# A change to a kernel

A Trainium2 kernel in Tile for eight cores. Each change is traced through the code before it is run; then its result is given, and at the end why.

## The inputs

From the reference program:

~~~python
D_MODEL = 2048
BATCH = 1
SEQ = 256
DEPTH = 1
HEAD_DIM = 128
N_HEADS_MOBA = D_MODEL // (2 * HEAD_DIM)
N_HEADS_FOX = D_MODEL // (2 * HEAD_DIM)
MOBA_WIDTH = N_HEADS_MOBA * HEAD_DIM
FOX_WIDTH = N_HEADS_FOX * HEAD_DIM
MOBA_BLOCK = 256
MOBA_TOPK = 3
MOBA_Q_CHUNK = 64
FOX_Q_BLOCK = 128
D_FF = 4 * D_MODEL
RMS_EPS = 1e-6
IN_WIDTHS = (MOBA_WIDTH, MOBA_WIDTH, MOBA_WIDTH,
             FOX_WIDTH, FOX_WIDTH, FOX_WIDTH,
             N_HEADS_FOX,
             D_MODEL, D_MODEL)
D_IN = sum(IN_WIDTHS)
kernel_name = "moba_fox_gated_hybrid_layer"
_drawn_inputs = setup_float32
def setup_float32(seed: int = 0) -> dict:
    key = jax.random.key(0)
    ks = jax.random.split(key, 11)
    f32 = jnp.float32
    def normal(k, shape, scale):
        return jax.random.normal(k, shape, f32) * scale
    return {
        "x": normal(ks[0], (BATCH, SEQ, D_MODEL), 1.0),
        "norm_mix_g": 1.0 + normal(ks[1], (D_MODEL,), 0.02),
        "w_in": normal(ks[2], (D_MODEL, D_IN), D_MODEL ** -0.5),
        "b_forget": 2.0 + normal(ks[3], (N_HEADS_FOX,), 0.5),
        "w_proj_a": normal(ks[4], (MOBA_WIDTH, D_MODEL), MOBA_WIDTH ** -0.5),
        "w_proj_b": normal(ks[5], (FOX_WIDTH, D_MODEL), FOX_WIDTH ** -0.5),
        "w_out": normal(ks[6], (D_MODEL, D_MODEL), D_MODEL ** -0.5),
        "norm_mlp_g": 1.0 + normal(ks[7], (D_MODEL,), 0.02),
        "w_up": normal(ks[8], (D_MODEL, D_FF), D_MODEL ** -0.5),
        "w_down": normal(ks[9], (D_FF, D_MODEL), D_FF ** -0.5),
        "norm_final_g": 1.0 + normal(ks[10], (D_MODEL,), 0.02),
    }
def setup_float32(seed=0):
    import zlib
    import numpy as np
    out = dict(_drawn_inputs(seed))
    spreads = {}
    factors = {'norm_mix_g': 5.752, 'norm_mlp_g': 3.209, 'norm_final_g': 2.87}
    for name, (base, spread) in spreads.items():
        noise = np.random.default_rng([zlib.crc32(name.encode()), seed]).standard_normal(out[name].shape)
        drawn = base * np.exp(spread * noise) if base else spread * noise
        out[name] = __import__('jax').numpy.asarray(drawn.astype(out[name].dtype))
    for name, factor in factors.items():
        out[name] = (out[name] * factor).astype(out[name].dtype)
    return out
def setup_inputs():
    return {k: jnp.asarray(v).astype(jnp.bfloat16) for k, v in setup_float32(0).items()}
~~~

## The kernel

This version passes the check below.

~~~python
import numpy as np
import ml_dtypes
from concourse import mybir, bass
BF = mybir.dt.bfloat16
F32 = mybir.dt.float32
ALU = mybir.AluOpType
ACT = mybir.ActivationFunctionType
AX = mybir.AxisListType
D = 2048
KT = 16
EPS = 1e-6
SCALE = 128.0 ** -0.5
NEG = -1e30
ALL = ("core_a", "core_b", "hbm")
def input_shard_spec():
    return {
        "w_proj_a": (None, ALL),
        "w_proj_b": (None, ALL),
        "w_out": (None, ALL),
        "norm_mlp_g": (ALL,),
        "w_up": (None, ALL),
        "w_down": (ALL, None),
    }
def _consts():
    bf = ml_dtypes.bfloat16
    p = np.arange(128)
    ident = np.eye(128, dtype=np.float32)
    tri = (p[:, None] <= p[None, :]).astype(np.float32)
    mask = np.where(p[None, :] <= p[:, None], 0.0, NEG).astype(np.float32)
    base = np.zeros((128, 136), np.float32)
    base[p, 7 + (p % 16) * 8] = 1.0
    perm = np.zeros((128, 128), np.float32)
    perm[p, (p % 16) * 8 + p // 16] = 1.0
    grp = (p[:, None] // 8 == p[None, :] // 8).astype(np.float32)
    after = -(p[:, None] > p[None, :]).astype(np.float32)
    early = np.concatenate([ident, tri, after, mask], axis=1).astype(bf)
    late = np.concatenate([base, perm, grp], axis=1).astype(bf)
    par = np.zeros((8, 4), np.float32)
    for c in range(8):
        if c < 4:
            par[c, 0] = 2.0 ** -(2 * c + 1)
            par[c, 1] = 2.0 ** -(2 * c + 2)
        else:
            par[c, 2] = -1.0
            par[c, 3] = -1.0
    return early, late, par
def kernel(tc, ins, outs):
    nc = tc.nc
    x = ins["x"]
    w_in = ins["w_in"]
    out = outs[0]
    early_np, late_np, par_np = _consts()
    early_d = nc.inline_tensor(early_np, name="c_early")
    late_d = nc.inline_tensor(late_np, name="c_late")
    par_d = nc.inline_tensor(par_np, name="c_par")
    pid_sp = nc.sync.partition_id()
    V, S, T = nc.vector, nc.scalar, nc.tensor
    with (
        tc.sbuf_pool(name="w", bufs=1) as wp,
        tc.sbuf_pool(name="act", bufs=1) as ap,
        tc.sbuf_pool(name="tmp", bufs=2) as tp,
        tc.psum_pool(name="ps", bufs=8) as pp,
        tc.manual_schedule(engines={mybir.EngineType.PE, mybir.EngineType.DVE, mybir.EngineType.Activation, mybir.EngineType.SP}),
    ):
        def bank(name):
            return pp.tile([128, 512], F32, name=name, tag="ps")
        queued = []
        held = {}
        def wait_for(inst, name, why):
            tc.add_manual_dep(inst, name, mybir.DependencyInfo(mybir.DependencyClass.Sync, mybir.DependencyReason.DATA), reason=why)
        def mark(name, i):
            for inst in held.get(name, ()):
                wait_for(inst, i.ins.name, "exchange first")
        def load(dst, src, after=None):
            i = nc.sync.dma_start(out=dst, in_=src, allow_slow_non_contiguous=True)
            depth = 7 if len(queued) < 24 else 4
            if len(queued) >= depth:
                wait_for(i.ins, queued[-depth].name, "bounded load queue")
            if after:
                held.setdefault(after, []).append(i.ins)
            queued.append(i.ins)
        early = ap.tile([128, 512], BF, name="early")
        late = ap.tile([128, 392], BF, name="late")
        par = ap.tile([128, 4], F32, name="par")
        bfg = ap.tile([128, 2], BF, name="bfg")
        gst = ap.tile([128, 128], BF, name="gst")
        gst2 = ap.tile([2, 128], BF, name="gst2")
        g3 = ap.tile([128, 256], BF, name="g3")
        x_sb = ap.tile([128, 2, D], BF, name="x_sb")
        x_own = ap.tile([128, 2, 256], BF, name="x_own")
        xT = ap.tile([128, KT, 256], BF, name="xT")
        wq = wp.tile([128, KT, 770], BF, name="wq", tag="wA")
        wg = wp.tile([128, KT, 2, 256], BF, name="wg", tag="wB")
        wpa = wp.tile([128, 8, 256], BF, name="wpa")
        wpb = wp.tile([128, 8, 256], BF, name="wpb")
        wo = wp.tile([128, KT, 256], BF, name="wo")
        wu = wp.tile([128, KT, 1024], BF, name="wu")
        ident = early[:, 0:128]
        tri = early[:, 128:256]
        after = early[:, 256:384]
        mask = early[:, 384:512]
        perm = late[:, 136:264]
        nc.scalar.dma_start(out=early[:, 0:128], in_=early_d[:, 0:128])
        nc.scalar.dma_start(out=gst[0:16, :], in_=ins["norm_mix_g"][:].rearrange("(k p) -> k p", p=128))
        nc.scalar.preload_act_table_set("natural_log_exp_and_others")
        w3 = w_in[:, :].rearrange("(k p) n -> p k n", p=128)
        xv = x[0, :, :].rearrange("(h p) d -> p h d", p=128)
        qoff = pid_sp * 256 + (pid_sp // 4) * 2048
        def load_x(c):
            load(x_sb[:, :, c * 512:(c + 1) * 512], xv[:, :, c * 512:(c + 1) * 512])
        def load_w(c, js):
            ks = slice(4 * c, 4 * c + 4)
            for j in js:
                load(wq[:, ks, j * 256:(j + 1) * 256], w3[:, ks, bass.ds(qoff + j * 1024, 256)])
        load_x(0)
        load_w(0, (0, 1))
        load_x(1)
        load(wq[:, :, 768:770], w3[:, :, bass.ds(6144 + (pid_sp % 4) * 2, 2)])
        load_w(0, (2,))
        load_w(1, (0, 1))
        load_x(2)
        load_w(1, (2,))
        load_x(3)
        load_w(2, (0, 1, 2))
        load(early[:, 128:512], early_d[:, 128:512])
        load(par[:], par_d[bass.ds(pid_sp, 1), :].broadcast_to([128, 4]))
        load(bfg[:], ins["b_forget"][bass.ds((pid_sp % 4) * 2, 2)].unsqueeze(0).broadcast_to([128, 2]))
        load_w(3, (2, 0, 1))
        for j in range(2):
            for c in range(4):
                ks = slice(c * 4, c * 4 + 4)
                load(wg[:, ks, j, :], w3[:, ks, bass.ds(pid_sp * 256 + 6152 + j * 2048, 256)])
        for wt, nm in ((wpa, "w_proj_a"), (wpb, "w_proj_b")):
            for c in range(2):
                ks = slice(c * 4, c * 4 + 4)
                load(wt[:, ks, :], ins[nm][:, :].rearrange("(k p) n -> p k n", p=128)[:, ks, :])
        load(gst2[:], ins["norm_mlp_g"][:].rearrange("(k p) -> k p", p=128))
        load(x_own[:], xv[:, :, bass.ds(pid_sp * 256, 256)])
        for c in range(4):
            ks = slice(c * 4, c * 4 + 4)
            load(wo[:, ks, :], ins["w_out"][:, :].rearrange("(k p) n -> p k n", p=128)[:, ks, :],
                 after={0: "o_src0", 2: "o_src1"}.get(c))
        wu3 = ins["w_up"][:, :].rearrange("(k p) n -> p k n", p=128)
        for c in range(16):
            ks, fs = slice(c % 8 * 2, c % 8 * 2 + 2), slice(c // 8 * 512, c // 8 * 512 + 512)
            load(wu[:, ks, fs], wu3[:, ks, fs], after={1: "m_src0", 7: "x2_src0", 8: "x2_src1"}.get(c))
        load(late[:], late_d[:, :])
        load(g3[:], ins["norm_final_g"][:].rearrange("(j c) -> j c", c=256).unsqueeze(0).broadcast_to([16, 8, 256]))
        wd3 = ins["w_down"][:, :].rearrange("(k p) n -> p k n", p=128)
        wdA = wp.tile([128, 6, D], BF, name="wdA", tag="wA")
        wdB = wp.tile([128, 2, D], BF, name="wdB", tag="wB")
        wd = [wdA[:, f, :] for f in range(6)] + [wdB[:, f, :] for f in range(2)]
        for n in range(4):
            ns = slice(n * 512, n * 512 + 512)
            for c in range(0, 6, 2):
                load(wdA[:, c:c + 2, ns], wd3[:, c:c + 2, ns])
            load(wdB[:, :, ns], wd3[:, 6:8, ns])
        groups = [list(range(8))]
        o_src = [ap.tile([128, 256], BF, name=f"o_src{h}") for h in range(2)]
        o_all = [ap.tile([128, 8, 256], BF, name=f"o_all{h}") for h in range(2)]
        m_src = [ap.tile([128, 256], BF, name=f"m_src{h}") for h in range(2)]
        m_all = ap.tile([128, 8, 256], BF, name="m_all")
        m_half = [ap.tile([128, 8, 128], BF, name=f"m_half{t}") for t in range(2)]
        x2_src = [ap.tile([128, 256], BF, name=f"x2_src{h}") for h in range(2)]
        x2_all = [ap.tile([128, 8, 256], BF, name=f"x2_all{h}") for h in range(2)]
        xr_src = [ap.tile([128, 256], BF, name=f"xr_src{h}") for h in range(2)]
        xr_own = [ap.tile([128, 256], BF, name=f"xr_own{h}") for h in range(2)]
        rs_src = [[ap.tile([128, 512], BF, name=f"rs_src{h}{n}") for n in range(4)] for h in range(2)]
        rs_own = [[ap.tile([128, 512], BF, name=f"rs_own{h}{n}") for n in range(4)] for h in range(2)]
        f_src = [ap.tile([128, 256], BF, name=f"f_src{h}") for h in range(2)]
        f_all = [ap.tile([128, 8, 256], BF, name=f"f_all{h}") for h in range(2)]
        shared = o_all + [m_all] + m_half + x2_all + xr_own + rs_own[0] + rs_own[1] + f_all
        with (
            tc.collective(replica_groups=groups, shared_outs=[t[:] for t in shared], sems=24) as cc,
        ):
            sem_i = [0]
            def gather(dst, src):
                s = cc.sems[sem_i[0]]
                sem_i[0] += 1
                inc = cc.remote_dma_broadcast_einops(dst, src, remote_sem=s, repeat="R p f -> S p R f")
                cc.wait_inc(s, inc, acquire=[dst])
            def a2a(dst, src):
                s = cc.sems[sem_i[0]]
                sem_i[0] += 1
                inc = cc.remote_dma_broadcast_einops(dst, src, remote_sem=s, rearrange="R (S t) f -> S (R t) f")
                cc.wait_inc(s, inc, acquire=[dst])
            warm = ap.tile([128, 256], BF, name="warm")
            V.memset(warm[:], 1.0)
            epsb = ap.tile([128, 1], F32, name="epsb")
            V.memset(epsb[:], EPS)
            onesf = ap.tile([128, 128], F32, name="onesf")
            V.memset(onesf[:], 1.0)
            wps = bank("wps")
            for _ in range(10):
                T.matmul(wps[:, 0:256], lhsT=warm[:, 0:128], rhs=warm[:], start=True, stop=True)
            gT = ap.tile([128, 16], F32, name="gT")
            identf = ap.tile([128, 128], F32, name="identf")
            def gain_cols():
                gps = bank("gps")
                gpsb = gps[:].bitcast(BF)
                T.transpose(gpsb[:, 0:16], gst[0:16, :], early[0:16, 0:16])
                V.tensor_copy(gT[:], gpsb[:, 0:16])
            q_ps, k_ps = bank("q_ps"), bank("k_ps")
            v_ps = [bank("v_ps0"), bank("v_ps1")]
            ss = ap.tile([128, 2, 4], F32, name="ss")
            def x_chunk(c):
                for e in range(2):
                    tps = bank("tps")
                    tpsb = tps[:].bitcast(BF).rearrange("p (k t) -> p k t", t=256)
                    for k in range(2):
                        for h in range(2):
                            kk = c * 4 + e * 2 + k
                            T.transpose(tpsb[:, k, h * 128:(h + 1) * 128], x_sb[:, h, kk * 128:(kk + 1) * 128], ident)
                    if c == 0 and e == 0:
                        gain_cols()
                    for k in range(2):
                        kk = c * 4 + e * 2 + k
                        if e == 0:
                            V.tensor_scalar_mul(xT[:, kk, :], tpsb[:, k, :], gT[:, kk:kk + 1])
                        else:
                            S.activation(xT[:, kk, :], tpsb[:, k, :], ACT.Copy, scale=gT[:, kk:kk + 1])
                for h in range(2):
                    sq = tp.tile([128, 512], BF, name="sq")
                    S.activation(sq[:], x_sb[:, h, c * 512:(c + 1) * 512], ACT.Square, accum_out=ss[:, h, c:c + 1])
            def q_mm(kk, j):
                ps = (q_ps, k_ps)[j]
                for t in range(2):
                    o = j * 256 + t * 128
                    T.matmul(ps[:, t * 256:(t + 1) * 256], lhsT=wq[:, kk, o:o + 128], rhs=xT[:, kk, :],
                             start=kk == 0 and t == 0, stop=kk == KT - 1, skip_group_check=True)
            def v_mm(kk):
                for h in range(2):
                    T.matmul(v_ps[h][:, 0:258], lhsT=xT[:, kk, h * 128:(h + 1) * 128], rhs=wq[:, kk, 512:770],
                             start=kk == 0, stop=kk == KT - 1)
            def q_chunk(c):
                for j in range(2):
                    for kk in range(4 * c, 4 * c + 4):
                        q_mm(kk, j)
            def v_chunk(c):
                for kk in range(4 * c, 4 * c + 4):
                    v_mm(kk)
            x_chunk(0)
            q_chunk(0)
            x_chunk(1)
            V.tensor_copy(identf[:], ident)
            v_chunk(0)
            q_chunk(1)
            x_chunk(2)
            v_chunk(1)
            x_chunk(3)
            q_chunk(2)
            v_chunk(2)
            rstd = ap.tile([128, 2], F32, name="rstd")
            sst = ap.tile([128, 2], F32, name="sst")
            V.tensor_reduce(sst[:], ss[:], axis=AX.X, op=ALU.add)
            S.activation(rstd[:], sst[:], ACT.Ln, scale=1.0 / D, bias=epsb[:])
            S.activation(rstd[:], rstd[:], ACT.Exp, scale=-0.5)
            dg = ap.tile([128, 2, 128], F32, name="dg")
            for h in range(2):
                V.tensor_scalar(dg[:, h, :], identf[:], rstd[:, h:h + 1], SCALE ** 0.5, ALU.mult, ALU.mult)
            v_chunk(3)
            r_ps = bank("r_ps")
            T.matmul(r_ps[:, 0:256], lhsT=onesf[:], rhs=dg[:].rearrange("p a b -> p (a b)"), start=True, stop=True)
            rbc = ap.tile([128, 256], F32, name="rbc")
            V.tensor_copy(rbc[:], r_ps[:, 0:256])
            q_chunk(3)
            tg = [[ap.tile([128, 256], F32, name=f"tg{h}{j}") for j in range(2)] for h in range(2)]
            g_ps = {}
            def gate_steps():
                for j, h in ((0, 0), (1, 0), (0, 1), (1, 1)):
                    ps = bank("g_ps")
                    g_ps[j, h] = ps
                    for t in range(2):
                        for kk in range(KT):
                            T.matmul(ps[:, t * 128:(t + 1) * 128], lhsT=wg[:, kk, j, t * 128:(t + 1) * 128],
                                     rhs=xT[:, kk, h * 128:(h + 1) * 128], start=kk == 0, stop=kk == KT - 1)
                            yield
            steps = gate_steps()
            def fill(n):
                for _ in range(n):
                    next(steps, None)
            def gate_out(j, h):
                V.tensor_tensor(tg[h][j][:].rearrange("p (a b) -> p a b", b=128), g_ps[j, h][:, 0:256].rearrange("p (a b) -> p a b", b=128),
                                rbc[:, h * 128:(h + 1) * 128].unsqueeze(1).broadcast_to([128, 2, 128]), ALU.mult)
                S.activation(tg[h][j][:], tg[h][j][:], ACT.Tanh, scale=0.5 / SCALE ** 0.5)
            z = ap.tile([128, 2, 2], F32, name="z")
            vt = ap.tile([128, 2, 256], BF, name="vt")
            for h in range(2):
                V.scalar_tensor_tensor(z[:, h, :], v_ps[h][:, 256:258], rstd[:, h:h + 1], bfg[:], ALU.mult, ALU.add)
            za = ap.tile([128, 2, 2], F32, name="za")
            S.activation(za[:], z[:], ACT.Abs)
            S.activation(za[:], za[:], ACT.Exp, scale=-1.0)
            S.activation(za[:], za[:], ACT.Ln, bias=1.0)
            qT = ap.tile([128, 2, 2, 128], F32, name="qT")
            kT = ap.tile([128, 2, 2, 128], F32, name="kT")
            q4 = q_ps[:].rearrange("p (t h n) -> p t h n", t=2, h=2)
            k4 = k_ps[:].rearrange("p (t h n) -> p t h n", t=2, h=2)
            def evac(dst, src, h):
                V.tensor_tensor(dst[:, :, h, :], src[:, :, h, :],
                                rbc[:, h * 128:(h + 1) * 128].unsqueeze(1).broadcast_to([128, 2, 128]), ALU.mult)
            evac(qT, q4, 0)
            evac(qT, q4, 1)
            lf = ap.tile([128, 2, 2], F32, name="lf")
            V.scalar_tensor_tensor(lf[:], z[:], 0.0, za[:], ALU.min, ALU.subtract)
            V.tensor_tensor(lf[:], lf[:], par[:, 2:4].unsqueeze(1).broadcast_to([128, 2, 2]), ALU.mult)
            V.tensor_tensor(lf[:], lf[:], par[:, 0:2].unsqueeze(1).broadcast_to([128, 2, 2]), ALU.add)
            lfh = ap.tile([128, 2, 2], BF, name="lfh")
            lfl = ap.tile([128, 2, 2], BF, name="lfl")
            V.tensor_copy(lfh[:], lf[:])
            V.tensor_tensor(lfl[:], lf[:], lfh[:], ALU.subtract)
            for h in range(2):
                S.activation(vt[:, h, :], v_ps[h][:, 0:256], ACT.Copy, scale=rstd[:, h:h + 1])
            evac(kT, k4, 0)
            evac(kT, k4, 1)
            s_ps = [bank("s_ps0"), bank("s_ps1")]
            s3 = [s_ps[0][:, 0:256].rearrange("p (h j) -> p h j", h=2), s_ps[1][:].rearrange("p (h j) -> p h j", h=2)]
            pr = [ap.tile([128, 2, 256], BF, name=f"pr{h}") for h in range(2)]
            pT = [ap.tile([128, 2, 2, 128], BF, name=f"pT{h}") for h in range(2)]
            def bcast(t, h, hd):
                return t[:, h, hd:hd + 1].broadcast_to([128, 128])
            def scores(h):
                n = 128 * (h + 1)
                d = h * 128
                for hd in range(2):
                    T.matmul(s3[h][:, hd, d:d + 128], lhsT=ident, rhs=mask, start=hd == 0, stop=False, skip_group_check=True)
                for hd in range(2):
                    T.matmul(s3[h][:, hd, 0:n], lhsT=qT[:, hd, h, :], rhs=kT[:, hd, 0:h + 1, :].rearrange("p a b -> p (a b)"),
                             start=False, stop=False, skip_group_check=True)
                for hd in range(2):
                    for lx in (lfh, lfl):
                        T.matmul(s3[h][:, hd, 0:128], lhsT=bcast(lx, 0, hd), rhs=after if h else tri, start=False,
                                 stop=h == 0 and lx is lfl, skip_group_check=True)
                        if h == 1:
                            T.matmul(s3[h][:, hd, 128:256], lhsT=bcast(lx, 1, hd), rhs=tri, start=False,
                                     stop=lx is lfl, skip_group_check=True)
            def softmax(h):
                n = 128 * (h + 1)
                mx = tp.tile([128, 2], F32, name="mx")
                V.tensor_reduce(mx[:], s3[h][:, :, 0:n], axis=AX.X, op=ALU.max, negate=True)
                sm = tp.tile([128, 2], F32, name="sm")
                for hd in range(2):
                    S.activation(pr[h][:, hd, 0:n], s3[h][:, hd, 0:n], ACT.Exp, bias=mx[:, hd:hd + 1], accum_out=sm[:, hd:hd + 1])
                return sm
            def normalize(h, sm):
                n = 128 * (h + 1)
                V.reciprocal(sm[:], sm[:])
                for hd in range(2):
                    V.tensor_scalar(pr[h][:, hd, 0:n], pr[h][:, hd, 0:n], sm[:, hd:hd + 1], 0.5, ALU.mult, ALU.mult)
            t_ps = {}
            def transp(h):
                t_ps[h] = bank("t_ps")
                tb = t_ps[h][:].bitcast(BF).rearrange("p (h j q) -> p h j q", h=2, q=128)
                for hd in range(2):
                    for j in range(h + 1):
                        T.transpose(tb[:, hd, j, :], pr[h][:, hd, j * 128:(j + 1) * 128], ident)
                if h == 0:
                    S.activation(pT[h][:, :, 0:1, :], tb[:, :, 0:1, :], ACT.Copy)
                else:
                    V.tensor_copy(pT[h][:], tb[:, :, 0:2, :])
            def pv(h):
                o_ps = bank("o_ps")
                for hd in range(2):
                    for j in range(h + 1):
                        T.matmul(o_ps[:, hd * 128:(hd + 1) * 128], lhsT=vt[:, j, hd * 128:(hd + 1) * 128], rhs=pT[h][:, hd, j, :],
                                 start=j == 0, stop=j == h)
                mark(f"o_src{h}", V.tensor_copy(o_src[h][:], o_ps[:, 0:256]))
                gather(o_all[h][:], o_src[h][:])
            def proj(h):
                p_ps = [[bank(f"p_ps{ab}{t}") for t in range(2)] for ab in range(2)]
                o4 = o_all[h][:].rearrange("p r (a b) -> p (r a) b", b=128)
                tt = [tp.tile([128, 256], F32, name=f"tt{ab}") for ab in range(2)]
                for t in range(2):
                    cs = slice(t * 128, (t + 1) * 128)
                    for ab in range(2):
                        wsb = wpa if ab == 0 else wpb
                        ps = p_ps[ab][t][:, 0:128]
                        for kk in range(8):
                            T.matmul(ps, lhsT=wsb[:, kk, cs], rhs=o4[:, ab * 8 + kk, :], start=kk == 0, stop=kk == 7)
                        V.scalar_tensor_tensor(tt[ab][:, cs], tg[h][ab][:, cs], 1.0, ps, ALU.add, ALU.mult)
                    last = V.tensor_tensor(m_src[h][:, cs], tt[0][:, cs], tt[1][:, cs], ALU.add)
                    if h == 1:
                        gather(m_half[t][:], m_src[h][:, cs])
                mark(f"m_src{h}", last)
                if h == 0:
                    gather(m_all[:], m_src[h][:])
            fill(8)
            scores(0)
            sm0 = softmax(0)
            normalize(0, sm0)
            scores(1)
            transp(0)
            sm1 = softmax(1)
            fill(7)
            pv(0)
            normalize(1, sm1)
            fill(17)
            transp(1)
            gate_out(0, 0)
            fill(8)
            pv(1)
            fill(24)
            gate_out(1, 0)
            proj(0)
            fill(32)
            gate_out(0, 1)
            fill(32)
            gate_out(1, 1)
            nc.scalar.preload_act_table_set("natural_log_exp_and_others")
            proj(1)
            gps2 = bank("gps2")
            gpsb2 = gps2[:].bitcast(BF)
            T.transpose(gpsb2[:, 0:2], gst2[:], early[0:2, 0:2])
            gT2 = ap.tile([128, 2], F32, name="gT2")
            V.tensor_copy(gT2[:], gpsb2[:, 0:2])
            x2r = [ap.tile([128, 2, 128], BF, name=f"x2r{h}") for h in range(2)]
            for h in range(2):
                m4 = m_all[:].rearrange("p r (a b) -> p r a b", b=128)
                w_ps = [bank("w_ps0"), bank("w_ps1")]
                for t in range(2):
                    wps = w_ps[t][:, 0:128]
                    T.matmul(wps, lhsT=x_own[:, h, t * 128:(t + 1) * 128], rhs=ident, start=True, stop=False)
                    for i in range(KT):
                        a, r = i // 8, i % 8
                        T.matmul(wps, lhsT=wo[:, 2 * r + a, t * 128:(t + 1) * 128],
                                 rhs=m4[:, r, a, :] if h == 0 else m_half[a][:, r, :], start=False, stop=i == KT - 1)
                    if t == 0:
                        S.activation(x2_src[h][:, 0:128], wps, ACT.Copy, scale=gT2[:, 0:1])
                    else:
                        mark(f"x2_src{h}", V.tensor_scalar_mul(x2_src[h][:, 128:256], wps, gT2[:, 1:2]))
                gather(x2_all[h][:], x2_src[h][:])
                S.activation(x2r[h][:, 0, :], w_ps[0][:, 0:128], ACT.Copy)
                V.tensor_copy(x2r[h][:, 1, :], w_ps[1][:, 0:128])
            def own_rows(h):
                xt_ps = bank("xt_ps")
                xtb = xt_ps[:].bitcast(BF)
                for t in range(2):
                    T.transpose(xtb[:, t * 128:(t + 1) * 128], x2r[h][:, t, :], ident)
                V.tensor_copy(xr_src[h][:], xtb[:, 0:256])
                a2a(xr_own[h][:], xr_src[h][:])
            own_rows(0)
            u = [ap.tile([128, 8, 128], BF, name=f"u{h}") for h in range(2)]
            for f2, h in ((0, 0), (0, 1), (1, 0), (1, 1)):
                x4 = x2_all[h][:].rearrange("p r (a b) -> p (r a) b", b=128)
                h_ps = bank("h_ps")
                for f in range(4):
                    ff = f2 * 4 + f
                    for kk in range(KT):
                        T.matmul(h_ps[:, f * 128:(f + 1) * 128], lhsT=wu[:, kk, ff * 128:(ff + 1) * 128], rhs=x4[:, kk, :],
                                 start=kk == 0, stop=kk == KT - 1)
                hr = tp.tile([128, 512], BF, name="hr")
                S.activation(hr[:], h_ps[:], ACT.Relu)
                V.tensor_tensor(u[h][:, f2 * 4:f2 * 4 + 4, :].rearrange("p a b -> p (a b)"), hr[:], hr[:], ALU.mult)
                if f2 == 0 and h == 0:
                    own_rows(1)
            grpf = ap.tile([128, 128], F32, name="grpf")
            V.tensor_copy(grpf[:], late[:, 264:392])
            xp = [ap.tile([128, 256], F32, name=f"xp{h}") for h in range(2)]
            r2 = [ap.tile([128, 1], F32, name=f"r2{h}") for h in range(2)]
            y_ps = {}
            def own_stats(h):
                xp_ps = bank("xp_ps")
                T.matmul(xp_ps[:, 0:256], lhsT=perm, rhs=xr_own[h][:], start=True, stop=True)
                S.activation(xp[h][:], xp_ps[:, 0:256], ACT.Copy)
                sq = tp.tile([128, 256], BF, name="sq3")
                sr = tp.tile([128, 1], F32, name="sr")
                S.activation(sq[:], xp[h][:], ACT.Square, accum_out=sr[:])
                return sr
            def own_scale(h, sr):
                rr_ps = bank("rr_ps")
                T.matmul(rr_ps[:, 0:1], lhsT=grpf[:], rhs=sr[:], start=True, stop=True)
                V.tensor_scalar(r2[h][:], rr_ps[:, 0:1], 1.0 / D, EPS, ALU.mult, ALU.add)
                V.reciprocal(r2[h][:], r2[h][:])
            def down(h, n, last=False):
                if last:
                    for i in range(2):
                        d_ps = bank("d_ps")
                        o = n * 512 + i * 256
                        for ff in range(8):
                            T.matmul(d_ps[:, 0:256], lhsT=u[h][:, ff, :], rhs=wd[ff][:, o:o + 256], start=ff == 0, stop=ff == 7)
                        cs = slice(i * 256, i * 256 + 256)
                        if i == 0:
                            S.activation(rs_src[h][n][:, cs], d_ps[:, 0:256], ACT.Copy)
                        else:
                            mark("rs_last", V.tensor_copy(rs_src[h][n][:, cs], d_ps[:, 0:256]))
                        a2a(rs_own[h][n][:, cs], rs_src[h][n][:, cs])
                    return
                d_ps = bank("d_ps")
                for ff in range(8):
                    T.matmul(d_ps[:], lhsT=u[h][:, ff, :], rhs=wd[ff][:, n * 512:(n + 1) * 512], start=ff == 0, stop=ff == 7)
                if n % 2:
                    S.activation(rs_src[h][n][:], d_ps[:], ACT.Copy)
                else:
                    V.tensor_copy(rs_src[h][n][:], d_ps[:])
                a2a(rs_own[h][n][:], rs_src[h][n][:])
            def reduce_rows(h, n):
                if n == 0:
                    y_ps[h] = bank("y_ps")
                for i in range(2):
                    j = n * 2 + i
                    T.matmul(y_ps[h][:, 0:256], lhsT=late[:, 7 - j:135 - j], rhs=rs_own[h][n][:, i * 256:(i + 1) * 256],
                             start=j == 0, stop=j == 7)
            def final_a(h):
                x3 = tp.tile([128, 256], F32, name="x3")
                sq = tp.tile([128, 256], BF, name="sq4")
                s3_ = tp.tile([128, 2], F32, name="s3")
                for i in range(2):
                    cs = slice(i * 128, (i + 1) * 128)
                    V.scalar_tensor_tensor(x3[:, cs], y_ps[h][:, cs], r2[h][:], xp[h][:, cs], ALU.mult, ALU.add)
                    S.activation(sq[:, cs], x3[:, cs], ACT.Square, accum_out=s3_[:, i:i + 1])
                xg = tp.tile([128, 256], F32, name="xg")
                V.tensor_tensor(xg[:], x3[:], g3[:], ALU.mult)
                return xg, s3_
            def final_b(h, xg, s3_):
                z_ps = bank("z_ps")
                T.matmul(z_ps[:, 0:1], lhsT=grpf[:], rhs=s3_[:, 0:1], start=True, stop=False)
                T.matmul(z_ps[:, 0:1], lhsT=grpf[:], rhs=s3_[:, 1:2], start=False, stop=True)
                r3 = tp.tile([128, 1], F32, name="r3")
                S.activation(r3[:], z_ps[:, 0:1], ACT.Ln, scale=1.0 / D, bias=epsb[:])
                S.activation(r3[:], r3[:], ACT.Exp, scale=-0.5)
                V.tensor_scalar_mul(f_src[h][0:64], xg[0:64], r3[0:64])
                S.activation(f_src[h][64:128], xg[64:128], ACT.Copy, scale=r3[64:128])
                ov = out[0, h * 128:(h + 1) * 128, :].rearrange("(r t) (j c) -> (t j) r c", t=16, j=8)
                pieces = 4 if h == 1 else 1
                n = 128 // pieces
                for i in range(pieces):
                    ps = slice(i * n, (i + 1) * n)
                    gather(f_all[h][ps], f_src[h][ps])
                for i in range(pieces):
                    ps = slice(i * n, (i + 1) * n)
                    st = (nc.sync if i % 2 == 0 else nc.scalar).dma_start(out=ov[ps], in_=f_all[h][ps])
                    if h == 0:
                        held["rs_last"] = [st.ins]
            sr0 = own_stats(0)
            down(0, 0)
            own_scale(0, sr0)
            sr1 = own_stats(1)
            down(0, 1)
            own_scale(1, sr1)
            down(0, 2)
            down(0, 3)
            down(1, 0)
            for n in range(4):
                reduce_rows(0, n)
            fa0 = final_a(0)
            down(1, 1)
            final_b(0, *fa0)
            down(1, 2)
            reduce_rows(1, 0)
            down(1, 3, last=True)
            for n in range(1, 4):
                reduce_rows(1, n)
            fa1 = final_a(1)
            final_b(1, *fa1)
~~~

## The check

Each version is built for the chip and then run in the instruction-level simulator with its race detector on. The run must end, and the outputs must be finite and agree with the reference within bounds. A version can fail by a data race, a semaphore race, a deadlock, NaN or inf, wrong values, a read of memory that it has not written, or a refusal by the build. The simulator fills memory that was never written with NaN and refuses most reads of bytes that still belong to an earlier tile. Tile gives a tile its slot at its first write; tiles of one tag take their slots in the order in which the code first writes them, while other ready work may be reordered; a deadlock over slots is found when the kernel is built.

## Change 1, to the kernel above

~~~diff
--- before.py
+++ after.py
@@ -29,12 +29,10 @@
     mask = np.where(p[None, :] <= p[:, None], 0.0, NEG).astype(np.float32)
     base = np.zeros((128, 136), np.float32)
     base[p, 7 + (p % 16) * 8] = 1.0
-    perm = np.zeros((128, 128), np.float32)
-    perm[p, (p % 16) * 8 + p // 16] = 1.0
     grp = (p[:, None] // 8 == p[None, :] // 8).astype(np.float32)
     after = -(p[:, None] > p[None, :]).astype(np.float32)
     early = np.concatenate([ident, tri, after, mask], axis=1).astype(bf)
-    late = np.concatenate([base, perm, grp], axis=1).astype(bf)
+    late = np.concatenate([base, grp], axis=1).astype(bf)
     par = np.zeros((8, 4), np.float32)
     for c in range(8):
         if c < 4:
@@ -80,7 +78,7 @@
                 held.setdefault(after, []).append(i.ins)
             queued.append(i.ins)
         early = ap.tile([128, 512], BF, name="early")
-        late = ap.tile([128, 392], BF, name="late")
+        late = ap.tile([128, 264], BF, name="late")
         par = ap.tile([128, 4], F32, name="par")
         bfg = ap.tile([128, 2], BF, name="bfg")
         gst = ap.tile([128, 128], BF, name="gst")
@@ -99,7 +97,6 @@
         tri = early[:, 128:256]
         after = early[:, 256:384]
         mask = early[:, 384:512]
-        perm = late[:, 136:264]
         nc.scalar.dma_start(out=early[:, 0:128], in_=early_d[:, 0:128])
         nc.scalar.dma_start(out=gst[0:16, :], in_=ins["norm_mix_g"][:].rearrange("(k p) -> k p", p=128))
         nc.scalar.preload_act_table_set("natural_log_exp_and_others")
@@ -143,7 +140,7 @@
         wu3 = ins["w_up"][:, :].rearrange("(k p) n -> p k n", p=128)
         for c in range(16):
             ks, fs = slice(c % 8 * 2, c % 8 * 2 + 2), slice(c // 8 * 512, c // 8 * 512 + 512)
-            load(wu[:, ks, fs], wu3[:, ks, fs], after={1: "m_src0", 7: "x2_src0", 8: "x2_src1"}.get(c))
+            load(wu[:, ks, fs], wu3[:, ks, fs], after={1: "m_src0", 5: "m_src1", 6: "x2_src0", 8: "x2_src1"}.get(c))
         load(late[:], late_d[:, :])
         load(g3[:], ins["norm_final_g"][:].rearrange("(j c) -> j c", c=256).unsqueeze(0).broadcast_to([16, 8, 256]))
         wd3 = ins["w_down"][:, :].rearrange("(k p) n -> p k n", p=128)
@@ -165,13 +162,15 @@
         x2_all = [ap.tile([128, 8, 256], BF, name=f"x2_all{h}") for h in range(2)]
         xr_src = [ap.tile([128, 256], BF, name=f"xr_src{h}") for h in range(2)]
         xr_own = [ap.tile([128, 256], BF, name=f"xr_own{h}") for h in range(2)]
-        rs_src = [[ap.tile([128, 512], BF, name=f"rs_src{h}{n}") for n in range(4)] for h in range(2)]
-        rs_own = [[ap.tile([128, 512], BF, name=f"rs_own{h}{n}") for n in range(4)] for h in range(2)]
+        rs_src0 = ap.tile([128, D], BF, name="rsh_src")
+        rs_own0 = ap.tile([128, 8, 256], BF, name="rsh_own")
+        rs_src = [ap.tile([128, 512], BF, name=f"rs_src{n}") for n in range(4)]
+        rs_own = [ap.tile([128, 512], BF, name=f"rs_own{n}") for n in range(4)]
         f_src = [ap.tile([128, 256], BF, name=f"f_src{h}") for h in range(2)]
         f_all = [ap.tile([128, 8, 256], BF, name=f"f_all{h}") for h in range(2)]
-        shared = o_all + [m_all] + m_half + x2_all + xr_own + rs_own[0] + rs_own[1] + f_all
+        shared = o_all + [m_all] + m_half + x2_all + xr_own + [rs_own0] + rs_own + f_all
         with (
-            tc.collective(replica_groups=groups, shared_outs=[t[:] for t in shared], sems=24) as cc,
+            tc.collective(replica_groups=groups, shared_outs=[t[:] for t in shared], sems=21) as cc,
         ):
             sem_i = [0]
             def gather(dst, src):
@@ -179,22 +178,19 @@
                 sem_i[0] += 1
                 inc = cc.remote_dma_broadcast_einops(dst, src, remote_sem=s, repeat="R p f -> S p R f")
                 cc.wait_inc(s, inc, acquire=[dst])
-            def a2a(dst, src):
+            def a2a(dst, src, pattern="R (S t) f -> S (R t) f"):
                 s = cc.sems[sem_i[0]]
                 sem_i[0] += 1
-                inc = cc.remote_dma_broadcast_einops(dst, src, remote_sem=s, rearrange="R (S t) f -> S (R t) f")
+                inc = cc.remote_dma_broadcast_einops(dst, src, remote_sem=s, rearrange=pattern)
                 cc.wait_inc(s, inc, acquire=[dst])
             warm = ap.tile([128, 256], BF, name="warm")
             V.memset(warm[:], 1.0)
             epsb = ap.tile([128, 1], F32, name="epsb")
             V.memset(epsb[:], EPS)
-            onesf = ap.tile([128, 128], F32, name="onesf")
-            V.memset(onesf[:], 1.0)
             wps = bank("wps")
             for _ in range(10):
                 T.matmul(wps[:, 0:256], lhsT=warm[:, 0:128], rhs=warm[:], start=True, stop=True)
             gT = ap.tile([128, 16], F32, name="gT")
-            identf = ap.tile([128, 128], F32, name="identf")
             def gain_cols():
                 gps = bank("gps")
                 gpsb = gps[:].bitcast(BF)
@@ -242,7 +238,6 @@
             x_chunk(0)
             q_chunk(0)
             x_chunk(1)
-            V.tensor_copy(identf[:], ident)
             v_chunk(0)
             q_chunk(1)
             x_chunk(2)
@@ -255,14 +250,18 @@
             V.tensor_reduce(sst[:], ss[:], axis=AX.X, op=ALU.add)
             S.activation(rstd[:], sst[:], ACT.Ln, scale=1.0 / D, bias=epsb[:])
             S.activation(rstd[:], rstd[:], ACT.Exp, scale=-0.5)
-            dg = ap.tile([128, 2, 128], F32, name="dg")
-            for h in range(2):
-                V.tensor_scalar(dg[:, h, :], identf[:], rstd[:, h:h + 1], SCALE ** 0.5, ALU.mult, ALU.mult)
+            rq = ap.tile([128, 2], F32, name="rq")
+            rqh = ap.tile([128, 2], BF, name="rqh")
+            rql = ap.tile([128, 2], BF, name="rql")
+            V.tensor_scalar_mul(rq[:], rstd[:], SCALE ** 0.5)
+            V.tensor_scalar_mul(rqh[:], rstd[:], SCALE ** 0.5)
+            V.tensor_tensor(rql[:], rq[:], rqh[:], ALU.subtract)
             v_chunk(3)
             r_ps = bank("r_ps")
-            T.matmul(r_ps[:, 0:256], lhsT=onesf[:], rhs=dg[:].rearrange("p a b -> p (a b)"), start=True, stop=True)
-            rbc = ap.tile([128, 256], F32, name="rbc")
-            V.tensor_copy(rbc[:], r_ps[:, 0:256])
+            for h in range(2):
+                for rx in (rqh, rql):
+                    T.matmul(r_ps[:, h * 128:(h + 1) * 128], lhsT=rx[:, h:h + 1].broadcast_to([128, 128]), rhs=ident,
+                             start=rx is rqh, stop=rx is rql)
             q_chunk(3)
             tg = [[ap.tile([128, 256], F32, name=f"tg{h}{j}") for j in range(2)] for h in range(2)]
             g_ps = {}
@@ -287,6 +286,8 @@
             vt = ap.tile([128, 2, 256], BF, name="vt")
             for h in range(2):
                 V.scalar_tensor_tensor(z[:, h, :], v_ps[h][:, 256:258], rstd[:, h:h + 1], bfg[:], ALU.mult, ALU.add)
+            rbc = ap.tile([128, 256], F32, name="rbc")
+            V.tensor_copy(rbc[:], r_ps[:, 0:256])
             za = ap.tile([128, 2, 2], F32, name="za")
             S.activation(za[:], z[:], ACT.Abs)
             S.activation(za[:], za[:], ACT.Exp, scale=-1.0)
@@ -301,12 +302,13 @@
             evac(qT, q4, 0)
             evac(qT, q4, 1)
             lf = ap.tile([128, 2, 2], F32, name="lf")
-            V.scalar_tensor_tensor(lf[:], z[:], 0.0, za[:], ALU.min, ALU.subtract)
-            V.tensor_tensor(lf[:], lf[:], par[:, 2:4].unsqueeze(1).broadcast_to([128, 2, 2]), ALU.mult)
-            V.tensor_tensor(lf[:], lf[:], par[:, 0:2].unsqueeze(1).broadcast_to([128, 2, 2]), ALU.add)
+            lt = ap.tile([128, 2, 2], F32, name="lt")
             lfh = ap.tile([128, 2, 2], BF, name="lfh")
             lfl = ap.tile([128, 2, 2], BF, name="lfl")
-            V.tensor_copy(lfh[:], lf[:])
+            slope = par[:, 0:2].unsqueeze(1).broadcast_to([128, 2, 2])
+            V.scalar_tensor_tensor(lt[:], z[:], 0.0, za[:], ALU.min, ALU.subtract)
+            V.scalar_tensor_tensor(lf[:], lt[:], par[:, 2:3], slope, ALU.mult, ALU.add)
+            V.scalar_tensor_tensor(lfh[:], lt[:], par[:, 2:3], slope, ALU.mult, ALU.add)
             V.tensor_tensor(lfl[:], lf[:], lfh[:], ALU.subtract)
             for h in range(2):
                 S.activation(vt[:, h, :], v_ps[h][:, 0:256], ACT.Copy, scale=rstd[:, h:h + 1])
@@ -383,25 +385,26 @@
                 mark(f"m_src{h}", last)
                 if h == 0:
                     gather(m_all[:], m_src[h][:])
-            fill(8)
+            fill(13)
             scores(0)
             sm0 = softmax(0)
             normalize(0, sm0)
             scores(1)
+            fill(3)
             transp(0)
             sm1 = softmax(1)
-            fill(7)
+            fill(10)
             pv(0)
             normalize(1, sm1)
-            fill(17)
+            fill(20)
             transp(1)
             gate_out(0, 0)
-            fill(8)
+            fill(11)
             pv(1)
-            fill(24)
+            fill(19)
             gate_out(1, 0)
             proj(0)
-            fill(32)
+            fill(20)
             gate_out(0, 1)
             fill(32)
             gate_out(1, 1)
@@ -436,89 +439,99 @@
                 for t in range(2):
                     T.transpose(xtb[:, t * 128:(t + 1) * 128], x2r[h][:, t, :], ident)
                 V.tensor_copy(xr_src[h][:], xtb[:, 0:256])
-                a2a(xr_own[h][:], xr_src[h][:])
+                a2a(xr_own[h][:], xr_src[h][:], "R (S t) f -> S (t R) f")
             own_rows(0)
             u = [ap.tile([128, 8, 128], BF, name=f"u{h}") for h in range(2)]
             for f2, h in ((0, 0), (0, 1), (1, 0), (1, 1)):
                 x4 = x2_all[h][:].rearrange("p r (a b) -> p (r a) b", b=128)
                 h_ps = bank("h_ps")
-                for f in range(4):
+                order = [(f, kk) for f in range(4) for kk in range(KT)]
+                if h == 0:
+                    order.sort(key=lambda i: i[1])
+                for i, (f, kk) in enumerate(order):
                     ff = f2 * 4 + f
-                    for kk in range(KT):
-                        T.matmul(h_ps[:, f * 128:(f + 1) * 128], lhsT=wu[:, kk, ff * 128:(ff + 1) * 128], rhs=x4[:, kk, :],
-                                 start=kk == 0, stop=kk == KT - 1)
+                    T.matmul(h_ps[:, f * 128:(f + 1) * 128], lhsT=wu[:, kk, ff * 128:(ff + 1) * 128], rhs=x4[:, kk, :],
+                             start=i == 0 if h == 0 else kk == 0, stop=kk == KT - 1, skip_group_check=h == 0)
                 hr = tp.tile([128, 512], BF, name="hr")
                 S.activation(hr[:], h_ps[:], ACT.Relu)
                 V.tensor_tensor(u[h][:, f2 * 4:f2 * 4 + 4, :].rearrange("p a b -> p (a b)"), hr[:], hr[:], ALU.mult)
                 if f2 == 0 and h == 0:
                     own_rows(1)
             grpf = ap.tile([128, 128], F32, name="grpf")
-            V.tensor_copy(grpf[:], late[:, 264:392])
-            xp = [ap.tile([128, 256], F32, name=f"xp{h}") for h in range(2)]
-            r2 = [ap.tile([128, 1], F32, name=f"r2{h}") for h in range(2)]
-            y_ps = {}
+            V.tensor_copy(grpf[:], late[:, 136:264])
+            xq = [ap.tile([128, 256], (F32, BF)[h], name=f"xq{h}") for h in range(2)]
+            eq = [ap.tile([128, 1], F32, name=f"eq{h}") for h in range(2)]
+            y_ps = bank("y_ps")
             def own_stats(h):
-                xp_ps = bank("xp_ps")
-                T.matmul(xp_ps[:, 0:256], lhsT=perm, rhs=xr_own[h][:], start=True, stop=True)
-                S.activation(xp[h][:], xp_ps[:, 0:256], ACT.Copy)
                 sq = tp.tile([128, 256], BF, name="sq3")
                 sr = tp.tile([128, 1], F32, name="sr")
-                S.activation(sq[:], xp[h][:], ACT.Square, accum_out=sr[:])
+                S.activation(sq[:], xr_own[h][:], ACT.Square, accum_out=sr[:])
                 return sr
             def own_scale(h, sr):
                 rr_ps = bank("rr_ps")
                 T.matmul(rr_ps[:, 0:1], lhsT=grpf[:], rhs=sr[:], start=True, stop=True)
-                V.tensor_scalar(r2[h][:], rr_ps[:, 0:1], 1.0 / D, EPS, ALU.mult, ALU.add)
-                V.reciprocal(r2[h][:], r2[h][:])
-            def down(h, n, last=False):
-                if last:
-                    for i in range(2):
+                q = tp.tile([128, 1], F32, name="q")
+                V.tensor_scalar(q[:], rr_ps[:, 0:1], 1.0 / D, EPS, ALU.mult, ALU.add)
+                V.tensor_scalar(eq[h][:], q[:], q[:], EPS, ALU.mult, ALU.mult)
+                V.tensor_scalar_mul(xq[h][:], xr_own[h][:], q[:])
+                if h == 1:
+                    T.matmul(y_ps[:, 0:256], lhsT=ident, rhs=xq[1][:], start=True, stop=False)
+            def down(h, n):
+                if h == 1 and n == 3:
+                    for lo, w in ((0, 256), (256, 128), (384, 128)):
                         d_ps = bank("d_ps")
-                        o = n * 512 + i * 256
+                        o = n * 512 + lo
                         for ff in range(8):
-                            T.matmul(d_ps[:, 0:256], lhsT=u[h][:, ff, :], rhs=wd[ff][:, o:o + 256], start=ff == 0, stop=ff == 7)
-                        cs = slice(i * 256, i * 256 + 256)
-                        if i == 0:
-                            S.activation(rs_src[h][n][:, cs], d_ps[:, 0:256], ACT.Copy)
+                            T.matmul(d_ps[:, 0:w], lhsT=u[h][:, ff, :], rhs=wd[ff][:, o:o + w], start=ff == 0, stop=ff == 7)
+                        cs = slice(lo, lo + w)
+                        if lo < 384:
+                            S.activation(rs_src[n][:, cs], d_ps[:, 0:w], ACT.Copy)
                         else:
-                            mark("rs_last", V.tensor_copy(rs_src[h][n][:, cs], d_ps[:, 0:256]))
-                        a2a(rs_own[h][n][:, cs], rs_src[h][n][:, cs])
+                            mark("rs_last", V.tensor_copy(rs_src[n][:, cs], d_ps[:, 0:w]))
+                        if lo != 256:
+                            cs = slice(256 if lo else 0, 512 if lo else 256)
+                            a2a(rs_own[n][:, cs], rs_src[n][:, cs])
                     return
                 d_ps = bank("d_ps")
                 for ff in range(8):
                     T.matmul(d_ps[:], lhsT=u[h][:, ff, :], rhs=wd[ff][:, n * 512:(n + 1) * 512], start=ff == 0, stop=ff == 7)
+                dst = rs_src[n][:] if h else rs_src0[:, n * 512:(n + 1) * 512]
                 if n % 2:
-                    S.activation(rs_src[h][n][:], d_ps[:], ACT.Copy)
+                    S.activation(dst, d_ps[:], ACT.Copy)
                 else:
-                    V.tensor_copy(rs_src[h][n][:], d_ps[:])
-                a2a(rs_own[h][n][:], rs_src[h][n][:])
-            def reduce_rows(h, n):
-                if n == 0:
-                    y_ps[h] = bank("y_ps")
+                    V.tensor_copy(dst, d_ps[:])
+                if h == 1:
+                    a2a(rs_own[n][:], rs_src[n][:])
+                elif n == 3:
+                    a2a(rs_own0[:], rs_src0[:].rearrange("p (j f) -> p j f", j=8), "R (S t) j f -> S (t j) R f")
+            def reduce_rows(n):
                 for i in range(2):
                     j = n * 2 + i
-                    T.matmul(y_ps[h][:, 0:256], lhsT=late[:, 7 - j:135 - j], rhs=rs_own[h][n][:, i * 256:(i + 1) * 256],
-                             start=j == 0, stop=j == 7)
-            def final_a(h):
-                x3 = tp.tile([128, 256], F32, name="x3")
+                    T.matmul(y_ps[:, 0:256], lhsT=late[:, 7 - j:135 - j], rhs=rs_own[n][:, i * 256:(i + 1) * 256],
+                             start=False, stop=j == 7)
+            def sum_rows():
+                a4 = ap.tile([128, 4, 256], BF, name="a4")
+                a2 = ap.tile([128, 2, 256], F32, name="a2")
+                y0 = ap.tile([128, 256], F32, name="y0")
+                V.tensor_tensor(a4[:], rs_own0[:, 0:4, :], rs_own0[:, 4:8, :], ALU.add)
+                V.tensor_tensor(a2[:], a4[:, 0:2, :], a4[:, 2:4, :], ALU.add)
+                V.tensor_tensor(y0[:], a2[:, 0, :], xq[0][:], ALU.add)
+                V.tensor_tensor(y0[:], y0[:], a2[:, 1, :], ALU.add)
+                return y0[:]
+            def final_a(y):
                 sq = tp.tile([128, 256], BF, name="sq4")
-                s3_ = tp.tile([128, 2], F32, name="s3")
-                for i in range(2):
-                    cs = slice(i * 128, (i + 1) * 128)
-                    V.scalar_tensor_tensor(x3[:, cs], y_ps[h][:, cs], r2[h][:], xp[h][:, cs], ALU.mult, ALU.add)
-                    S.activation(sq[:, cs], x3[:, cs], ACT.Square, accum_out=s3_[:, i:i + 1])
-                xg = tp.tile([128, 256], F32, name="xg")
-                V.tensor_tensor(xg[:], x3[:], g3[:], ALU.mult)
-                return xg, s3_
-            def final_b(h, xg, s3_):
+                ss_ = tp.tile([128, 1], F32, name="ss4")
+                S.activation(sq[:], y, ACT.Square, accum_out=ss_[:])
+                xg = tp.tile([128, 256], BF, name="xg")
+                V.tensor_tensor(xg[:], y, g3[:], ALU.mult)
+                return xg, ss_
+            def final_b(h, xg, ss_):
                 z_ps = bank("z_ps")
-                T.matmul(z_ps[:, 0:1], lhsT=grpf[:], rhs=s3_[:, 0:1], start=True, stop=False)
-                T.matmul(z_ps[:, 0:1], lhsT=grpf[:], rhs=s3_[:, 1:2], start=False, stop=True)
+                T.matmul(z_ps[:, 0:1], lhsT=grpf[:], rhs=ss_[:], start=True, stop=True)
                 r3 = tp.tile([128, 1], F32, name="r3")
-                S.activation(r3[:], z_ps[:, 0:1], ACT.Ln, scale=1.0 / D, bias=epsb[:])
+                S.activation(r3[:], z_ps[:, 0:1], ACT.Ln, scale=1.0 / D, bias=eq[h][:])
                 S.activation(r3[:], r3[:], ACT.Exp, scale=-0.5)
-                V.tensor_scalar_mul(f_src[h][0:64], xg[0:64], r3[0:64])
-                S.activation(f_src[h][64:128], xg[64:128], ACT.Copy, scale=r3[64:128])
+                V.tensor_scalar_mul(f_src[h][:], xg[:], r3[:])
                 ov = out[0, h * 128:(h + 1) * 128, :].rearrange("(r t) (j c) -> (t j) r c", t=16, j=8)
                 pieces = 4 if h == 1 else 1
                 n = 128 // pieces
@@ -539,15 +552,12 @@
             down(0, 2)
             down(0, 3)
             down(1, 0)
-            for n in range(4):
-                reduce_rows(0, n)
-            fa0 = final_a(0)
             down(1, 1)
+            fa0 = final_a(sum_rows())
+            down(1, 2)
             final_b(0, *fa0)
-            down(1, 2)
-            reduce_rows(1, 0)
-            down(1, 3, last=True)
+            reduce_rows(0)
+            down(1, 3)
             for n in range(1, 4):
-                reduce_rows(1, n)
-            fa1 = final_a(1)
-            final_b(1, *fa1)
+                reduce_rows(n)
+            final_b(1, *final_a(y_ps[:, 0:256]))
~~~

### Trace

1. The hunks in order.
 - `perm` leaves `_consts`; `late` shrinks from 392 to 264 columns and `grp` moves to `136:264`.
 - `wu` load holds: `m_src1` is added at c=5, and `x2_src0` moves from c=7 to c=6.
 - `rs_src`/`rs_own` for h=0 become `rs_src0` [128,2048] and `rs_own0` [128,8,256]; `sems` goes from 24 to 21.
 - `a2a` takes a pattern; `onesf`, `identf` and `dg` go.
 - `rq`, `rqh`, `rql` feed `r_ps`; the `rbc` copy moves below `z`.
 - `lf` and `lfh` both come from `lt`; the `fill` counts change.
 - The up-projection for h=0 runs kk-outer in one bank with a single start.
 - The tail has `xq`, `eq`, one `y_ps`, `sum_rows`, a three-part last `down`, and a new closing order.

2. Constants. `base` is 136 wide and `grp` 128, so `late` is 264. `late[:, 7 - j:135 - j]` stays within columns 0..134, and `grpf` reads `late[:, 136:264]`. No printed line still uses `perm`, `onesf`, `identf` or `dg`. This closes.

3. Could the new holds make a cycle on the SP queue? The c=5 load waits for the last `m_src1` write in `proj(1)`. That needs `wpa`, `wpb`, `wg` and `o_all1`, whose loads precede `wu`; `wo` chunk 2 waits only for `o_src1`. The c=6 load waits for `x2_src0`, which needs `wo`, `x_own`, `gst2` and the m gathers, all queued earlier and none of them `wu`. c=8 waits likewise for `x2_src1`. `mark(f"m_src{h}", last)` runs for h=1, so the hold is honoured. No cycle.

4. Semaphores are taken one per call: o 2, `m_all` 1, `m_half` 2, x2 2, xr 2, `rs_own0` 1, the h=1 rows 3+2, f 1+4. The sum is 20, and 21 are declared. None is used twice, so no increment can meet another's wait.

5. The `r_ps` rewrite. `rqh` is the bf16 of rstd·SCALE^0.5 and `rql` the bf16 remainder. The product sums `rx[p]` times `ident[p,n]`, giving rx[n] on every row, about 16 bits kept. For h=0 start and stop complete before h=1's start; by the Trainium skill's PSUM page that start clears bits, not data, so columns 0..127 survive. `rbc` is written before the first `evac`, and `gate_out` runs later still. Closed.

6. `lf` is lt·par[2] + slope. `par[c,2]` equals `par[c,3]` in every row, so one [P,1] scalar replaces the pair. `lfh` rounds the same value on write. Equal to the old result.

7. Does any `gate_out` read a bank before its 32 steps? Running totals are 13, 16, 26, 46, then `gate_out(0, 0)` needing 32; 57, 76, then `gate_out(1, 0)` needing 64; 96, then `gate_out(0, 1)` needing 96; 128, then the last. Each is met.
 Slots: q, k, v0, v1, r, the first gate bank, s0 and s1 make eight. `t_ps` is the ninth and takes a bank released by evac or `rbc`, which wait for nothing later on PE. At `proj(0)` the third gate bank is live beside four `p_ps`; the second is already read. No slot cycle.

8. The kk-outer loop. For h=0, i=0 is (f=0, kk=0) with start=True and 128 output partitions, so the whole bank's bits clear. i=1..3 are f=1..3 at kk=0 without start: their bits are clear, so they overwrite. From i=4 on they add. The last trip is f=3, kk=15. A second start that would wipe partial sums does not occur. h=1 keeps contiguous per-f groups. Correct.

9. `xr_own` with `(t R)`: sender R's row t lands at partition 8t+R. The old path landed at 16R+t and then `perm` moved it to 8t+R. Same layout, and `grp` groups by p//8. Good.

10. `rs_own0`: the source is viewed [128, j=8, 256] and `R (S t) j f -> S (t j) R f` puts it at partition 8t+j, free slot R. This matches `xq`, `g3` and `ov`'s `(t j)`. Shapes agree: 16·8 partitions, 8 senders, 256. All four `down(0, n)` fill `rs_src0` before the call at n=3. The DMA page warns that a later dim stepping whole partitions mis-addresses in one access pattern; how the helper lowers `(t j)` is not printed, so no fault follows from it here.

11. Algebra of the tail. Formerly x3 = y/q + x with q = ms+EPS. Now q·x3 = y + q·x, and `eq` = q·q·EPS replaces EPS inside Ln, so the normalised value is identical. `sum_rows` adds 0..3 with 4..7, then pairs, then both halves with `xq[0]`: all eight senders once. `a4` and `xq[1]` round to bf16, about 2^-9 relative, comparable with the bf16 traffic already there.

12. `y_ps`: first written in `own_scale(1)` with start=True by `ident` times `xq[1]`, then j=0..7 with start=False and stop at j=7. No other group shares the bank, and it holds one slot to the end while the later `d_ps` and `z_ps` banks rotate through seven.
 In `final_a(y_ps[:, 0:256])` ScalarE squares and VectorE multiplies from the same bank. Could two reads collide? The PSUM page counts even ACT and DVE reads of one bank as a collision; Tile's bank tracking serialises same-bank pairs of two engines within a tensor, which closes it.

13. The last `down`: parts (0,256), (256,128), (384,128). The first a2a sends 0:256 after part one; the second sends 256:512 after both later parts. `mark("rs_last", ...)` comes after `final_b(0)` has set the hold. All bytes sent are written.

14. Space: `a4`, `a2` and `y0` add 5120 bytes. `onesf`, `identf`, `dg`, the `late` cut, `xp`, `x3` and `xg` return roughly 5.9 KB. The small tiles take a few hundred bytes, so there is no growth.

15. Weighing: no certain fault was met. The riskiest access is the `rs_own0` exchange, whose layout is closed by `"R (S t) j f -> S (t j) R f"` agreeing with `xq` and `g3`; its unseen lowering leaves some doubt. The forecast is a pass.

Verdict before the run: it passes the check (chance of passing: 80 in 100).

### Result

The version passed the check.

## Why change 1 passed

A near version deadlocked:

~~~text
concourse.bass_interp.DeadlockException: Deadlock detected!
Tile rs_own0_226 (needed by I-235, InstRemoteDMABroadcastHostgenTriggerAnt from kernel.py::173) is waiting for a slot of tag 'rs_own0' (without tag= or offset=, a tile's tag is its name) of pool 'act' (bufs=1); all of that tag's slots are held by rs_own0_221.
If the tiles on a line above must be live at the same time, raise bufs= for their tag or give some of them another tag.
Core 0, ins I-168, InstDMACopy from kernel.py::73 deadlocked waiting for instruction I-667, InstTensorTensor from kernel.py::382 to complete in instruction I-168
[cut]
~~~

From that version to this one:

~~~diff
--- before.py
+++ after.py
@@ -163,6 +163,6 @@
         xr_src = [ap.tile([128, 256], BF, name=f"xr_src{h}") for h in range(2)]
         xr_own = [ap.tile([128, 256], BF, name=f"xr_own{h}") for h in range(2)]
-        rs_src0 = ap.tile([128, D], BF, name="rs_src0")
-        rs_own0 = ap.tile([128, 8, 256], BF, name="rs_own0")
+        rs_src0 = ap.tile([128, D], BF, name="rsh_src")
+        rs_own0 = ap.tile([128, 8, 256], BF, name="rsh_own")
         rs_src = [ap.tile([128, 512], BF, name=f"rs_src{n}") for n in range(4)]
         rs_own = [ap.tile([128, 512], BF, name=f"rs_own{n}") for n in range(4)]
~~~

The riskiest place is the naming of the exchange buffers. The rule comes from the message: without `tag=` or `offset=`, "a tile's tag is its name", and pool `act` has `bufs=1`, so here two tiles of one name share one slot.

The near version named the h=0 buffer `name="rs_own0"`, while the h=1 list uses `name=f"rs_own{n}"`, which for n=0 gives the same name. Both tiles are in `shared`, passed through `shared_outs=[t[:] for t in shared]`. The message says `rs_own0_226`, needed by I-235, an InstRemoteDMABroadcastHostgenTriggerAnt, waits for a slot held by `rs_own0_221`. Creation order fits 221 being the h=0 tile and 226 the first of the list. Counted from the hunk headers, line 173 of kernel.py is the `tc.collective(...)` line, so I-235 comes from setting up the collective, which is handed both tiles; there it needs 226 while 221 still holds the only slot. The load I-168 waiting for I-667 is likely a follow-on stall: that load is held behind an `m_src` write.

This version writes `name="rsh_own"` and `name="rsh_src"`, so in pool `act` every tag has one tile. Those names are the only difference between the versions. The name `rs_src0` collided too, but the printed part of the message does not name it.

The kernel before the change used `f"rs_own{h}{n}"`, whose names are all distinct. The near version's deadlock was one over slots, which is found at build, so that version gave no outputs to compare.

The trace in hindsight. The forecast was right, but the trace closed this risk by no step. Steps 1 and 10 follow `rs_own0` as a variable, and step 14 counts bytes; none compares `name="rsh_own"` with `f"rs_own{n}"`, the check that separates this version from the near one.

Recounted: 20 semaphores used of 21; fill totals 13, 16, 26, 46, 57, 76, 96, 128; 5120 bytes added against 5888 returned in step 14.

Step 10 rested on the unprinted lowering of `"R (S t) j f -> S (t j) R f"`. The pass settles it in the simulator; for the chip it is not run. Step 12's same-bank ordering rests on Tile's bank tracking, and the race detector raised nothing.

To carry over. When a change merges or renames buffers in a pool with `bufs=1`, expand every f-string name and check that no two tiles live together get the same name, since without `tag=` or `offset=` a tile's name is its tag.
